# A change to a kernel

A Trainium2 kernel in Tile. Each change is traced through the code before it is run; then its result is given, and at the end why.

## The inputs

From the reference program:

~~~python
D_MODEL = 1024
BATCH = 1
SEQ = 1024
DEPTH = 1
A_HEADS = 8
A_KV_HEADS = 2
A_HEAD_DIM = 64
IDX_HEADS = 8
IDX_DIM = 64
TOPK_MAX = 256
B_HEADS = 8
B_HEAD_DIM = 64
A_WIDTH = A_HEADS * A_HEAD_DIM
B_WIDTH = B_HEADS * B_HEAD_DIM
MIX_WIDTH = A_WIDTH + B_WIDTH
A_KV_WIDTH = A_KV_HEADS * A_HEAD_DIM
IDX_Q_WIDTH = IDX_HEADS * IDX_DIM
IN_SPLITS = (A_WIDTH, A_KV_WIDTH, A_KV_WIDTH, IDX_Q_WIDTH, IDX_DIM, IDX_HEADS,
             B_WIDTH, B_WIDTH, B_WIDTH, B_HEADS)
IN_COLS = sum(IN_SPLITS)
Q_BLOCK = 128
N_GROUPS = 4
EXPERTS_PER_GROUP = 8
N_EXPERTS = N_GROUPS * EXPERTS_PER_GROUP
TOPK_EXPERT = 2
D_FF_EXPERT = D_MODEL // 4
N_MOD = 6
EPS = 1e-6
kernel_name = 'hymba_dsa_fox_hmoe_adaln_block'
_drawn_inputs = setup_inputs
def setup_inputs(seed: int = 0) -> dict:
    key = jax.random.key(seed)
    ks = jax.random.split(key, 20)
    f32 = jnp.float32
    nrm = lambda k, shape, s: jax.random.normal(k, shape, f32) * s
    return {
        'x': nrm(ks[0], (BATCH, SEQ, D_MODEL), 1.0),
        'c': nrm(ks[1], (BATCH, D_MODEL), 1.0),
        'w_ada': nrm(ks[2], (DEPTH, D_MODEL, N_MOD * D_MODEL), 0.5 * D_MODEL ** -0.5),
        'b_ada': nrm(ks[3], (DEPTH, N_MOD * D_MODEL), 0.01),
        'g_mix': 1.0 + nrm(ks[4], (DEPTH, D_MODEL), 0.01),
        'w_in': nrm(ks[5], (DEPTH, D_MODEL, IN_COLS), D_MODEL ** -0.5),
        'b_forget': jax.random.uniform(ks[6], (DEPTH, B_HEADS), f32, 1.0, 4.0),
        'g_out_a': 1.0 + nrm(ks[7], (DEPTH, A_WIDTH), 0.01),
        'g_out_b': 1.0 + nrm(ks[8], (DEPTH, B_WIDTH), 0.01),
        'w_out': nrm(ks[9], (DEPTH, MIX_WIDTH, D_MODEL), MIX_WIDTH ** -0.5),
        'g_ffn': 1.0 + nrm(ks[10], (DEPTH, D_MODEL), 0.01),
        'w_group': nrm(ks[11], (DEPTH, D_MODEL, N_GROUPS), D_MODEL ** -0.5),
        'b_group': nrm(ks[12], (DEPTH, N_GROUPS), 0.01),
        'w_router': nrm(ks[13], (DEPTH, N_GROUPS, D_MODEL, EXPERTS_PER_GROUP), D_MODEL ** -0.5),
        'b_router': nrm(ks[14], (DEPTH, N_GROUPS, EXPERTS_PER_GROUP), 0.01),
        'w_gate': nrm(ks[15], (DEPTH, N_EXPERTS, D_MODEL, D_FF_EXPERT), D_MODEL ** -0.5),
        'w_up': nrm(ks[16], (DEPTH, N_EXPERTS, D_MODEL, D_FF_EXPERT), D_MODEL ** -0.5),
        'w_down': nrm(ks[17], (DEPTH, N_EXPERTS, D_FF_EXPERT, D_MODEL), D_FF_EXPERT ** -0.5),
        'g_final': 1.0 + nrm(ks[18], (D_MODEL,), 0.01),
    }
def setup_inputs(seed=0):
    import zlib
    import numpy as np
    out = dict(_drawn_inputs(seed))
    spreads = {}
    factors = {'g_mix': 3.462,
     'g_out_a': 8.0,
     'g_out_b': 8.0,
     'g_ffn': 7.948,
     'b_group': 8.0,
     'b_router': 8.0,
     'g_final': 5.816}
    for name, (base, spread) in spreads.items():
        noise = np.random.default_rng([zlib.crc32(name.encode()), seed]).standard_normal(out[name].shape)
        drawn = base * np.exp(spread * noise) if base else spread * noise
        out[name] = __import__('jax').numpy.asarray(drawn.astype(out[name].dtype))
    for name, factor in factors.items():
        out[name] = (out[name] * factor).astype(out[name].dtype)
    return out
~~~

## The kernel

This version passes the check below. Parts that the changes do not touch are left out, as marked.

~~~python
from contextlib import ExitStack
import concourse.bass as bass
import concourse.tile as tile
from concourse import mybir
from concourse._compat import with_exitstack
from concourse.masks import make_identity
F32 = mybir.dt.float32
F32R = mybir.dt.float32r
BF = mybir.dt.bfloat16
I32 = mybir.dt.int32
U16 = mybir.dt.uint16
AF = mybir.ActivationFunctionType
OP = mybir.AluOpType
AX = mybir.AxisListType
D = 1024
L = 1024
NT = 8
# ... lines 18 to 22 left out
EPS = 1e-6
# ... lines 24 to 31 left out
def hymba_block(ctx: ExitStack, tc: tile.TileContext, x, c, w_ada, b_ada, g_mix, w_in, b_forget,
# ... lines 33 to 35 left out
    V, S, G, T, Q = nc.vector, nc.scalar, nc.gpsimd, nc.tensor, nc.sync
    dbg = dbg or {}
    const = ctx.enter_context(tc.tile_pool(name="const", bufs=1))
    upool = ctx.enter_context(tc.tile_pool(name="u", bufs=1))
    small = ctx.enter_context(tc.tile_pool(name="small", bufs=1))
    psum = ctx.enter_context(tc.tile_pool(name="psum", bufs=1, space=bass.MemoryType.PSUM))
    dram = ctx.enter_context(tc.tile_pool(name="dram", bufs=1, space=bass.MemoryType.DRAM))
    NU = 47
    def u(name, dt=F32, shape=(128, 1024)):
        return upool.tile(list(shape), dt, name=name, tag="u", bufs=NU)
# ... lines 46 to 49 left out
    at = {}
    ko = tc.keep_in_program_order
    def paced(i):
        return after(i, at["pace"]) if "pace" in at else i
    def mm(*a, **k):
        i = tc.keep_in_program_order(T.matmul(*a, **k))
        at["pe"] = i
        return i
# ... lines 58 to 61 left out
    def half(name, dt=F32, shape=(128, 512)):
        return small.tile(list(shape), dt, name=name, tag="half", bufs=3)
    def ps1(name, shape=(128, 512), dt=F32):
        return psum.tile(list(shape), dt, name=name, tag="p", bufs=4)
    def ps2(name, shape=(128, 1024), dt=F32):
        return psum.tile(list(shape), dt, name=name, tag="m", bufs=2)
    def sm(name, shape, dt=F32, bufs=2):
        return small.tile(list(shape), dt, name=name, tag=name, bufs=bufs)
# ... lines 70 to 89 left out
    identf = const.tile([128, 128], F32, name="identf")
# ... lines 91 to 97 left out
    G.affine_select(diag, diag, pattern=[[-1, 128]], compare_op=OP.is_ge, fill=-BIG, base=0,
                    channel_multiplier=1)
    diagT = const.tile([128, 128], BF, name="diagT")
    V.memset(diagT, 0.0)
    G.affine_select(diagT, diagT, pattern=[[1, 128]], compare_op=OP.is_ge, fill=-BIG, base=0,
                    channel_multiplier=-1)
    def rsqrt(dst, ssq, n, inv, pin=lambda i: i):
        v = sm("rs_v", [128, 8])
        a = sm("rs_a", [128, 8])
        b = sm("rs_b", [128, 8], I32)
        y = sm("rs_y", [128, 8])
        v, a, b, y = v[:, :n], a[:, :n], b[:, :n], y[:, :n]
        pin(V.tensor_scalar(v, ssq, inv, EPS, op0=OP.mult, op1=OP.add))
        pin(V.tensor_scalar(b, v.bitcast(I32), 1, None, op0=OP.logical_shift_right))
        pin(V.tensor_scalar(y.bitcast(I32), b, -1.0, float(0x5f3759df), op0=OP.mult, op1=OP.add))
        for k in range(3):
            pin(V.tensor_tensor(a, v, y, op=OP.mult))
            pin(V.scalar_tensor_tensor(a, a, -0.5, y, op0=OP.mult, op1=OP.mult))
            pin(V.scalar_tensor_tensor(dst if k == 2 else y, a, 1.5, y, op0=OP.add, op1=OP.mult))
# ... lines 117 to 127 left out
    def split(raw, name, shape=(128, 1024), eng=None, pin=False):
        hi = u(name + "h", F32R, shape)
        lo = u(name + "l", F32R, shape)
# ... lines 131 to 135 left out
    A = const.tile([128, 8], F32, name="A")
# ... lines 137 to 156 left out
        ko(S.activation(xt[i], xt[i], AF.Copy, scale=rs[:, i:i + 1]))
# ... lines 158 to 166 left out
    ko(S.activation(cs, ct, AF.Exp, scale=-1.0))
    V.tensor_scalar(cs, cs, 1.0, None, op0=OP.add)
# ... lines 169 to 198 left out
    for j in range(8):
        for q in range(4 if j == 7 else 1):
            sl = slice(q * 256, (q + 1) * 256) if j == 7 else slice(0, 1024)
# ... lines 202 to 212 left out
    def parts(raw, name, shape):
        hi, lo = u(name + "h", F32R, shape), u(name + "l", F32R, shape)
        ko(S.activation(hi, raw, AF.Copy))
        ko(V.tensor_tensor(lo, raw, hi.bitcast(F32), op=OP.subtract))
# ... lines 217 to 220 left out
    for k in range(NK):
        hi, lo, t = u(f"hh{k}", F32R), u(f"hl{k}", F32R), u("ht")
# ... lines 223 to 226 left out
        ko(S.activation(hi, xT[k], AF.Identity, scale=A[:, k:k + 1], bias=Sh[:, k:k + 1]))
        shift(k + 2)
        ko(V.tensor_tensor(lo, t, hi.bitcast(F32), op=OP.subtract))
# ... lines 230 to 237 left out
    PASSES = ((0, 0), (0, 1), (1, 0))
# ... lines 239 to 266 left out
        for hf in range(2):
# ... lines 268 to 285 left out
    for hf in range(2):
        sl = slice(hf * 512, (hf + 1) * 512)
# ... lines 288 to 300 left out
    def index_group(g, w=None):
        Q1 = {}
        for m in range(2):
# ... lines 304 to 306 left out
            for n0, n in ((256, 256), (512, 512)):
                sl = slice(n0, n0 + n)
# ... lines 309 to 319 left out
    def index_scores(Q1, i):
        w_ = (i + 1) * 128
# ... lines 322 to 351 left out
    for i in range(NT):
        T.transpose(p[:, i * 8:(i + 1) * 8], tz[64:72, i * 128:(i + 1) * 128], identf[64:72, 64:72])
# ... lines 354 to 356 left out
    def vtile(j, mark=None):
        t = u(f"VT{j}", shape=(128, 5, 192))
# ... lines 359 to 362 left out
    def vblock(j, t):
        b = j * NT + t
        return VT[b // 5][:, b % 5]
    def v_load(g):
        parts = []
        ng = sum(n for _, n in VG[g])
        kk = 1024 // ng
        for k0 in range(0, NK, kk):
# ... lines 371 to 375 left out
            parts.append(split(raw, "wv", (128, kk, ng), G, True))
        return kk, ng, parts
    def v_tile(g, wv, t, hook=None):
        kk, ng, parts = wv
        p = ps1("pvv")
        i = 0
        for k in range(NK):
            for a, b in PASSES:
                at["mm"] = T.matmul(p[:, :ng], hT[a][k][:, t * 128:(t + 1) * 128], parts[k // kk][b][:, k % kk, :],
# ... lines 385 to 388 left out
        for z in range(ng // 128):
            S.activation(vblock(2 * g + z, t).rearrange("p (h d) -> p h d", d=64)[:, 0:3:2],
                         p[:, z * 128:(z + 1) * 128].rearrange("p (h d) -> p h d", d=64), AF.Copy)
    VT = [vtile(j) for j in range(4)]
# ... lines 393 to 395 left out
    todo = list(range(NT))
    for i in range(2, NT):
# ... lines 398 to 402 left out
    for i in range(2, NT):
# ... lines 404 to 411 left out
    class Search:
        def __init__(self, tiles, signs):
            self.tiles, self.signs = tiles, signs
            n, z = len(tiles), tiles[0]
            self.cnt, self.need, self.low, self.a, self.b, self.lf = (
                const.tile([128, n], F32, name=f"{nm}{z}") for nm in ("cnt", "need", "low", "sga", "sgb", "lwf"))
            self.bits, self.top, self.g, self.li = (
                const.tile([128, n], I32, name=f"{nm}{z}") for nm in ("bits", "top", "flip", "lwi"))
# ... lines 420 to 426 left out
        def tally(self, i, src, thr, op=OP.is_ge):
            paced(V.tensor_scalar(mjunk[:, :(i + 1) * 128], src, thr, None, op0=op, op1=OP.add,
                                  accum_out=self.col(self.cnt, i)))
        def sign(self, i, src, scale):
            paced(S.activation(sjunk[:, :(i + 1) * 128], src, AF.Sign, bias=self.col(self.low, i), scale=scale,
                               accum_out=self.col(self.cnt, i)))
# ... lines 433 to 457 left out
        def update_signs(self, s):
            cnt, need, g = self.cnt, self.need, self.g
            if s == 0:
                for i in self.tiles:
                    w_ = 128.0 * (i + 1)
                    V.tensor_scalar(self.col(self.flag, i), self.col(cnt, i), w_, None, op0=OP.add)
                    V.tensor_scalar(self.col(need, i), self.col(cnt, i), -1.0, w_, op0=OP.mult, op1=OP.add)
# ... lines 465 to 511 left out
    sjunk = half("sjunk", BF, (128, 1024))
    finds = [Search(t, t[0] == 6) for t in GROUPS]
    def fthr(i):
        return next(f.col(f.bits.bitcast(F32), i) for f in finds if i in f.tiles)
# ... lines 516 to 535 left out
    def tick(n, mark=None):
        if mark is not None:
            at["pace"] = mark
        for _ in range(n):
            if next(steps, "end") == "end":
                return
    for j in range(4, 8):
        VT.append(vtile(j, mark))
# ... lines 544 to 553 left out
    for t in range(NT):
        v_tile(1, wv1, t, lambda: tick(1 + t % 2, at["mm"]))
    CU = u("CU", F32R)
    if True:
        R = slice(96, 104)
        z, a1 = u("fz"), u("fa")
        V.tensor_scalar(tz[R], tz[R], bfg[R], None, op0=OP.add)
        V.scalar_tensor_tensor(a1[R], tz[R], -1.0, tz[R], op0=OP.mult, op1=OP.max)
        S.activation(a1[R], a1[R], AF.Exp, scale=-1.0)
        S.activation(a1[R], a1[R], AF.Ln, bias=1.0)
        V.scalar_tensor_tensor(z[R], tz[R], 0.0, a1[R], op0=OP.min, op1=OP.subtract)
        V.tensor_tensor_scan(a1[R], ones[R, 0:1].to_broadcast([8, 1024]), z[R], 0.0, op0=OP.mult, op1=OP.add)
        dump("cum", a1[R])
        S.activation(CU[96:104], a1[R], AF.Copy)
        V.tensor_sub(CU[64:72], a1[R], CU[R].bitcast(F32))
        S.activation(CU[32:40], CU[R].bitcast(F32), AF.Copy, scale=-1.0)
        S.activation(CU[0:8], CU[64:72].bitcast(F32), AF.Copy, scale=-1.0)
    def proj_pair(w, cols, name, scale, beside=None):
        d = dram.tile([2, 128, L], F32, name=name)
        hi, lo = u("pjh", F32R), u("pjl", F32R)
        for hf in range(2):
            sl = slice(hf * 512, (hf + 1) * 512)
            p = proj_T(lambda k, a: w(k, a, cols), hf * 512, 512)
            S.activation(hi[:, sl], p, AF.Copy, scale=scale)
            V.scalar_tensor_tensor(lo[:, sl], p, scale, hi[:, sl].bitcast(F32), op0=OP.mult, op1=OP.subtract)
            if beside is None or not hf:
                tick(PT.pop(0), at["mm"])
            if beside:
                at["pe"] = at["pace"] = at["mm"]
                for f in beside[hf]:
                    f()
        Q.dma_start(d[0], hi.bitcast(F32))
        Q.dma_start(d[1], lo.bitcast(F32))
        return d
    QB, KB, QA = [None] * 4, [None] * 4, [None] * 4
    PT = [2] * 8 + [2] * 8 + [2] * 8
    for z in range(4):
        w, dst, g = wb, KB if z % 2 else QB, z // 2
        wb = load_b(z + 1) if z < 3 else load_k()
        for m in range(2):
            dst[g * 2 + m] = proj_pair(w, slice(m * 128, (m + 1) * 128), f"{'QK'[z % 2]}B{g}{m}", 1.0 if z % 2 else 0.125)
    madd, maskT = {}, {}
    mt = {}
    def mask_row(i):
        w_ = (i + 1) * 128
        thr = fthr(i)
        st = {}
        def above():
            st["ge"] = ge = u("ge", BF, (128, 2, 1024))
            st["gt"], st["eq"], st["need"] = ge[:, 0, :w_], ge[:, 1, :w_], sm("need", [128, 1])
            paced(V.tensor_scalar(st["gt"], score[i], thr, None, op0=OP.is_gt, op1=OP.add, accum_out=st["need"]))
# ... lines 605 to 607 left out
        def scan():
            st["pc"] = u("pc", shape=(128, w_))
            paced(V.tensor_tensor_scan(st["pc"], ones[:, 0:1].to_broadcast([128, w_]), st["eq"], 0.0, op0=OP.mult, op1=OP.add))
# ... lines 611 to 614 left out
        def big():
            if i // 2 not in mt:
                mt[i // 2] = u("madd", BF, (128, 2, 1024))
            madd[i] = mt[i // 2][:, i % 2, :w_]
# ... lines 619 to 621 left out
    def mask_col(kb):
        i0 = max(kb, 2)
        if kb % 2 == 0:
            mt[0] = u("maskT", BF, (128, 2, 1024))
        maskT[kb] = mt[0][:, kb % 2]
        p = ps1("pmt", (128, 1024), BF)
        for i in range(i0, NT):
            tr(p[:, i * 128:(i + 1) * 128], madd[i][:, kb * 128:(kb + 1) * 128], identb)
        S.activation(maskT[kb][:, i0 * 128:], p[:, i0 * 128:], AF.Copy)
        if kb < 2:
            paced(G.memset(maskT[kb][:, 0:256], 0.0))
            G.tensor_copy(maskT[kb][:, kb * 128:(kb + 1) * 128], diagT)
    MAIN = (slice(0, 64), slice(64, 128))
    OTHER = (slice(64, 128), slice(0, 64))
    E0 = (64, 0)
    qx, qy, kx, ky = [], [], [], []
    def operand_tiles(par):
        for lst, nm in ((qx, "qx"), (kx, "kx"), (qy, "qy"), (ky, "ky")):
            lst.append(u(f"{nm}{par}", F32R))
        for tl, n in ((qx[par], 2), (kx[par], 5)):
            paced(G.memset(tl[OTHER[par]].bitcast(F32), 0.0))
            G.memset(tl[E0[par]:E0[par] + n].bitcast(F32), 1.0)
    def cp(dst, src, q=None):
        (q or Q).dma_start(dst.bitcast(F32), src.bitcast(F32))
# ... lines 646 to 658 left out
    def max_steps(n):
# ... lines 660 to 662 left out
        def rows(i):
            if not mx:
                mx.append(sm("mx", [128, 8]))
            w_ = (i + 1) * 128
            p = ps2("pmax")
            plain = masked and i >= 2
            for n0 in range(0, w_, 512):
                m = min(512, w_ - n0)
                last = n0 + m == w_
                mm(p[:, n0:n0 + m], qx[par][:, i * 128:(i + 1) * 128], kx[par][:, n0:n0 + m],
                   start=True, stop=plain or not last)
                if last and not plain:
                    mm(p[:, i * 128:w_], identb, diag, start=False, stop=True)
            if plain:
                V.tensor_tensor_reduce(mjunk[:, :w_], p[:, :w_], madd[i], 1.0, NEG, OP.add, OP.max,
                                       accum_out=mx[0][:, i:i + 1])
            else:
                V.tensor_reduce(mx[0][:, i:i + 1], p[:, :w_], AX.X, OP.max)
        def finish():
            p = ps1("pmt2")
            tr(p[0:8, 0:128], mx[0], identf)
            mr = sm("mr", [8, 128], F32R, bufs=1)
            S.activation(mr, p[0:8, 0:128], AF.Copy, scale=-1.0)
            cp(qx[par][e + 4:e + 5], mr)
        return [((i + 1) * 0.11 + 0.2, lambda i=i: rows(i)) for i in range(NT)], finish
    def score_steps(n, P):
        par, masked = n % 2, n >= 8
        tl = {}
        def block(hf, kb):
            q0 = max(kb * 128, hf * 512)
            m = (hf + 1) * 512 - q0
            p = ps1("pst")
            free = not masked and q0 != kb * 128
            mm(p[:, :m], kx[par][:, kb * 128:(kb + 1) * 128], qx[par][:, q0:q0 + m], start=True, stop=False)
            mm(p[:, :m], ky[par][:, kb * 128:(kb + 1) * 128], qy[par][:, q0:q0 + m], start=False, stop=free)
            if masked:
                mm(p[:, :m], identb, maskT[kb][:, q0:q0 + m], start=False, stop=True)
            elif not free:
                mm(p[:, :128], identb, diagT, start=False, stop=True)
            if hf == 0:
                slot = (0, 0), (0, 512), (1, 0), (0, 896)
            else:
                slot = (0, 0), (0, 512), (1, 0), (1, 512), (2, 0), (2, 512), (3, 0), (2, 896)
            i, off = slot[kb]
            if (hf, i) not in tl:
                tl[hf, i] = u("P")
            P[hf, kb] = tl[hf, i][:, off:off + m], q0
            S.activation(P[hf, kb][0], p[:, :m], AF.Exp)
        return [((hf + 1) * 512 - max(kb * 128, hf * 512), lambda hf=hf, kb=kb: block(hf, kb))
                for hf in range(2) for kb in range(4 * hf + 4)]
    O = {}
    DEN = {}
    def otile(g, hf, z):
        return O[g, hf, z // 2][:, z % 2]
    def value_steps(n, P):
        j, par = (n % 8) // 2, n % 2
        g, blk, h = (1, 1 + j, 2 * j + par) if n < 8 else (0, 0, j + 4 * par)
        z, row = h // 2, MAIN[h % 2]
        cols = slice(0, 128) if par == 0 else slice(64, 192)
        po = {}
        def step(hf, kb):
            if kb == 0:
                po[hf] = ps1("po")
                if (g, hf, z // 2) not in O:
                    O[g, hf, z // 2] = u(f"O{g}{hf}", shape=(128, 2, 512))
                if (g, z) not in DEN:
                    DEN[g, z] = u("den")
            pt, q0 = P[hf, kb]
            mm(po[hf][:, q0 - hf * 512:], vblock(blk, kb)[:, cols], pt, start=(kb == 0), stop=(kb == 4 * hf + 3))
            if kb == 4 * hf + 3:
                S.activation(DEN[g, z][row, hf * 512:(hf + 1) * 512], po[hf][OTHER[par]], AF.Copy)
                S.activation(otile(g, hf, z)[row], po[hf][MAIN[par]], AF.Copy)
        return [((hf + 1) * 512 - max(kb * 128, hf * 512), lambda hf=hf, kb=kb: step(hf, kb))
                for hf in range(2) for kb in range(4 * hf + 4)]
    def normalise(g, z):
        den = DEN[g, z]
        st = {}
        def guess():
            st["r"] = r = u("rden")
            paced(S.activation(r, den, AF.Ln))
            S.activation(r, r, AF.Exp, scale=-1.0)
        def one():
            paced(V.tensor_tensor(den, den, st["r"], op=OP.mult))
        def two():
            paced(V.scalar_tensor_tensor(st["r"], den, 2.0, st["r"], op0=OP.subtract, op1=OP.mult))
        def times(hf):
            o = otile(g, hf, z)
            paced(V.scalar_tensor_tensor(o, o, -1.0, st["r"][:, hf * 512:(hf + 1) * 512], op0=OP.mult, op1=OP.mult))
        return [guess, one, two, lambda: times(0), lambda: times(1)]
# ... lines 752 to 754 left out
    def norm_steps(g, z, more=None):
        sq = []
        def squares():
            sq.append(u("osq", shape=(128, 2, 512)))
            for hf in range(2):
                paced(S.activation(sq[0][:, hf], otile(g, hf, z), AF.Square))
            if more is not None:
                paced(G.tensor_add(sq[0], sq[0], more[0]))
        def sums():
            p = ps1("psqc")
            for i in range(NT):
                mm(p[:, i:i + 1], sq[0][:, i // 4, (i % 4) * 128:(i % 4 + 1) * 128], ones[:, 0:1], start=True, stop=True)
            V.tensor_copy(ssq4[:, g, z], p[:, 0:8])
        squares.sq = sq
        return squares, sums
    def group_norm(g):
        t = sm("ssqt", [128, 8])
# ... lines 772 to 775 left out
        rsqrt(ro[:, g], t, 8, 1.0 / 512)
    def group_split(g, hf, jj):
        t = O[g, hf, jj]
        hi, lo = u("oh", F32R, (128, 2, 512)), u("ol", F32R, (128, 2, 512))
        paced(S.activation(hi, t, AF.Copy))
        V.tensor_sub(lo, t, hi.bitcast(F32))
        OH[g, hf, jj] = hi, lo
    held = {}
    def prep(n):
# ... lines 785 to 795 left out
        else:
# ... lines 797 to 801 left out
            sl = held["sl"]
            fill_q(par, QA[j])
            cp(qx[par][e + 2:e + 3], sl[h:h + 1], G)
            cp(qx[par][e + 3:e + 4], sl[32 + h:33 + h], G)
            fill_cross(par, QA[j], KA if n < 10 else None)
    def positions():
        pos = u("pos", F32R)
        ip = u("ip", I32)
        paced(G.iota(ip, pattern=[[1, 1024]], base=0, channel_multiplier=0))
        V.tensor_copy(pos, ip)
        sl, isl = u("sl", F32R), u("isl", I32)
        G.iota(isl[0:8, :], pattern=[[0, 1024]], base=126 << 23, channel_multiplier=-(1 << 23))
        V.tensor_copy(sl[0:8], isl[0:8].bitcast(F32))
        V.scalar_tensor_tensor(sl[32:40], pos[0:8].bitcast(F32), -1.0, isl[0:8].bitcast(F32),
                               op0=OP.mult, op1=OP.mult)
        held["pos"], held["sl"] = pos, sl
    def merge(streams, extra=()):
        todo = []
        for k, ((lo, hi), steps) in enumerate(streams):
            tot = sum(c for c, _ in steps) or 1.0
            t = 0.0
            for c, f in steps:
                todo.append((lo + (hi - lo) * (t + 0.5 * c) / tot, k, f))
                t += c
        todo += [(t, len(streams), f) for t, f in extra]
        for _, _, f in sorted(todo, key=lambda z: z[:2]):
# ... lines 828 to 831 left out
    def out_weights(g, j):
        raw = u("wor")
        paced(Q.dma_start(raw, dap(w_out, (g * 512 + j * 128) * D, [[D, 128], [1, D]])))
# ... lines 835 to 838 left out
    def router_weights():
# ... lines 840 to 842 left out
        for k in range(NK):
            mm(p[:, 0:36], sfb[:, k], wr[:, k], start=(k == 0), stop=(k == NK - 1))
        V.tensor_add(br, br, p[:, 0:36])
        V.tensor_tensor(wr, wr, late["afc"][:, :, None].to_broadcast([128, 8, 36]), op=OP.mult)
    def router_loads():
        paced(Q.dma_start(wr[:, :, 0:4], dap(w_group, 0, [[4, 128], [512, 8], [1, 4]])))
        for g in range(4):
            Q.dma_start(wr[:, :, 4 + 8 * g:12 + 8 * g], dap(w_router, g * 8192, [[8, 128], [1024, 8], [1, 8]]))
        Q.dma_start(br[:, 0:4], dap(b_group, 0, [[0, 128], [1, 4]]))
        Q.dma_start(br[:, 4:36], dap(b_router, 0, [[0, 128], [1, 32]]))
    MW = (0, 0.95)
    ROWS = {4: (7, 2), 5: (6, 3), 6: (5, 4)}
    def side(n):
        def spread(steps, lo, hi):
            return [(lo + (hi - lo) * (k + 0.5) / len(steps), f) for k, f in enumerate(steps)]
        r = []
        if n < 4:
            r += spread([lambda: tick(1, at["pe"])] * (3, 3, 3, 3)[n], 0, 0.9)
        if n == min(ROWS):
            for _ in steps:
                pass
        if n in ROWS:
            r += spread([f for i in ROWS[n] for f in mask_row(i)], *MW)
        if n == 5:
            r.append((0.3, positions))
        if n == 7:
            r += spread([lambda k=k: mask_col(k) for k in range(8)], 0.1, 1)
        if n in (8, 10, 12, 14):
            sec, nm = {8: (2, "gm"), 10: (3, "sf"), 12: (4, "af"), 14: (5, "gf")}[n]
            adds, fin = ada_steps(sec, nm)
            r += spread(adds, 0, 0.95)
            held["fin"] = fin
        if n in (9, 11, 13, 15):
            r.append((0.35, held.pop("fin")))
        if n in (10, 11):
            for z in (0, 1) if n == 10 else (2, 3):
                sq, su = norm_steps(1, z, held.get("sq"))
                held["sq"] = sq.sq
                r.append((0.1 + 0.4 * (z % 2), sq))
                if z == 3:
                    held.pop("sq")
                    held["su"] = su
        if n == 12:
            r += [(0.1, held.pop("su")), (0.2, lambda: group_norm(1))]
        if n == 13:
            r += spread([lambda hf=hf, jj=jj: group_split(1, hf, jj) for hf in range(2) for jj in range(2)], 0, 0.9)
        if n == 14:
            sq, su = norm_steps(0, 0)
            r.append((0.1, sq))
            sq, su = norm_steps(0, 2, sq.sq)
            r += [(0.3, sq), (0.8, su)]
        if n == 13:
            r.append((0.5, router_loads))
        if n == 14:
            r.append((0.6, router_weights))
# ... lines 898 to 902 left out
    def ada_steps(sec, name):
# ... lines 904 to 912 left out
        def finish():
            row = u(name)
            for hf in range(2):
                p = ps1("prow")
                mm(p, ones, acc[:, hf * 512:(hf + 1) * 512], start=True, stop=True)
                S.activation(row[:, hf * 512:(hf + 1) * 512], p, AF.Copy)
            late[name] = row
            if name in ("sf", "af"):
                p = ps1("pcol")
                for k in range(NK):
                    mm(p[:, k:k + 1], acc[:, k * 128:(k + 1) * 128], ones[:, 0:1], start=True, stop=True)
                col = const.tile([128, 8], F32, name=name + "c")
                if name == "sf":
# ... lines 926 to 931 left out
    KA = proj_pair(lambda k, a, sl: g2s[a][:, k, sl], slice(0, 128), "KA", 1.0)
    for m in range(4):
        if m == 2:
            rows, finish = max_steps(0)
            rows = [f for _, f in rows]
# ... lines 937 to 941 left out
        QA[m] = proj_pair(w, slice(m % 2 * 128, (m % 2 + 1) * 128), f"QA{m}", 0.125, beside)
# ... lines 943 to 951 left out
    at["pace"] = at["pe"] = at["mm"]
    after(S.preload_act_table_set("natural_log_exp_and_others"), at["mm"])
    if True:
# ... lines 955 to 957 left out
        for n in range(17):
            streams = []
            if n < 16:
                PP[n] = {}
                streams.append(((0.07, 0.65) if n else (0.25, 0.85), score_steps(n, PP[n])))
            if n:
                streams.append(((0, 1), value_steps(n - 1, PP[n - 1])))
            if n + 1 < 16:
                rows, finish = max_steps(n + 1)
                streams.append(((0.15, 0.65) if n else (0, 0.5), rows))
            extra = side(n)
            if n + 1 < 16:
                extra.append((0.75, finish))
            if n + 2 < 16:
                extra.append((0.79 if n else 0.9, lambda n=n: prep(n + 2)))
# ... lines 973 to 975 left out
            if n and n <= 8 and (n - 1) % 2:
                norm.append((1, (n - 1) // 2))
            if n - 1 in (10, 11, 14, 15):
                norm.append((0, {10: 0, 11: 2, 14: 1, 15: 3}[n - 1]))
        for f in normalise(*norm.pop()):
            f()
    sf, af, gf = (late[k] for k in ("sf", "af", "gf"))
    bro = u("bro")
    after(Q.dma_start(bro, dap(g_ffn, 0, [[0, 128], [1, D]])), at["pe"])
    V.scalar_tensor_tensor(af, af, 1.0, bro, op0=OP.add, op1=OP.mult)
    h2d = dram.tile([L, D], F32, name="h2d")
    x2d = dram.tile([L, D], F32, name="x2d")
    lg4 = const.tile([128, NT, 4], F32, name="lg4")
    lg32 = const.tile([128, NT, 32], F32, name="lg32")
    x2 = []
    def out_part(i, g, mid=None):
        if g:
            x2.append(u("x2"))
            paced(Q.dma_start(x2[i], dap(x, i * 128 * D, [[D, 128], [1, D]])))
        xi = x2[i]
        th, io = i // 4, (i % 4) * 128
        both = ps2("pout2") if g and i < 2 else None
        for hf in range(2):
            sl = slice(hf * 512, (hf + 1) * 512)
            p = ps1("pout") if both is None else both[:, sl]
            n = 0
            for z in range(4):
                hl = OH[g, th, z // 2]
                for a, b in PASSES:
                    at["out", i] = mm(p, hl[a][:, z % 2, io:io + 128], wo[g, z][b][:, sl], start=(n == 0), stop=(n == 11))
                    n += 1
            if mid and not hf:
                mid()
            if both is None:
                V.scalar_tensor_tensor(xi[:, sl], p, ro[:, g, i:i + 1], xi[:, sl], op0=OP.mult, op1=OP.add)
        if both is not None:
            V.scalar_tensor_tensor(xi, both, ro[:, g, i:i + 1], xi, op0=OP.mult, op1=OP.add)
        at["pace"] = at["pe"]
    fixed = {}
    def fix(name, dt=F32R, shape=(128, 1024)):
        if name not in fixed:
            fixed[name] = u(name, dt, shape)
        return fixed[name]
    r2s = const.tile([128, NT], F32, name="r2s")
    HT = {}
    H2V = ()
    def ffn_tile(i):
        xi = x2[i]
        h2t, h2p, sq = fix(f"h2t{i % 2}", F32), fix(f"y{i % 2}", F32, (128, 8, 128)), sm("sq1", [128, 1])
        S.activation(h2p, xi.rearrange("q (k p) -> q k p", k=8), AF.Square, accum_out=sq)
        G.tensor_mul(h2t, xi, af)
        rsqrt(r2s[:, i:i + 1], sq, 1, 1.0 / D)
        a, b = (t.rearrange("q (p k) -> q p k", k=8) for t in (h2t, sf))
        h2q = h2p.rearrange("q k p -> q p k")
        if i in H2V:
            V.scalar_tensor_tensor(h2q, a, r2s[:, i:i + 1], b, op0=OP.mult, op1=OP.add)
        else:
            S.activation(h2t, h2t, AF.Copy, scale=r2s[:, i:i + 1])
            G.tensor_tensor(h2q, a, b, op=OP.add)
        def put():
            Q.dma_start(h2d[i * 128:(i + 1) * 128], h2p.rearrange("q k p -> q (k p)"))
            Q.dma_start(x2d[i * 128:(i + 1) * 128], xi)
        return put
    def turn(i):
        p = ps2("ph2")
        for k in range(NK):
            tr(p[:, k * 128:(k + 1) * 128], x2[i][:, k * 128:(k + 1) * 128], identf)
        HT[i] = fix(f"xg{i % 2}", F32)
        S.activation(HT[i], p, AF.Copy)
    def logits(i):
        xT = HT[i]
        p = ps1("plg")
        for k in range(NK):
            mm(p[:, 0:36], xT[:, k * 128:(k + 1) * 128], wr[:, k], start=(k == 0), stop=(k == NK - 1))
        V.scalar_tensor_tensor(lg4[:, i], p[:, 0:4], r2s[:, i:i + 1], br[:, 0:4], op0=OP.mult, op1=OP.add)
        V.scalar_tensor_tensor(lg32[:, i], p[:, 4:36], r2s[:, i:i + 1], br[:, 4:36], op0=OP.mult, op1=OP.add)
    def const_iota(name, pattern, cm, base=0):
        n = 1
        for _, k in pattern:
            n *= k
        ti = half("ioi", I32, (128, n))
        G.iota(ti, pattern=pattern, base=base, channel_multiplier=cm)
        tf = const.tile([128, n], F32, name=name)
        V.tensor_copy(tf, ti)
# ... lines 1060 to 1064 left out
    G.affine_select(tri, tri, pattern=[[1, 128]], compare_op=OP.is_gt, fill=0.0, base=0, channel_multiplier=-1)
    V.memset(onesb, 1.0)
    ent = const.tile([128, NT, 2, 4], I32, name="ent")
    G.memset(ent, 0)
    G.iota(ent[:, :, :, 0], pattern=[[128, NT], [0, 2]], base=0, channel_multiplier=1)
    entf = ent.bitcast(F32)
    val = const.tile([128, NT, 2, 2], F32, name="val")
    V.tensor_scalar(val[:, :, :, 0], ent[:, :, :, 0], float(-FAR), None, op0=OP.add)
    places = const_iota("places", [[1, 128]], 0)
    ohs = const.tile([128, NT, 32], BF, name="ohs")
    slot = const.tile([128, NT, 2], I32, name="slot")
# ... lines 1076 to 1079 left out
    oh = mjunk.bitcast(F32).rearrange("p (t c e) -> p t c e", t=NT, c=2)
    gb = const.tile([128, NT], F32, name="gb")
    m12 = const.tile([128, NT, 2], F32, name="m12")
    pos = const.tile([128, NT, 2], F32, name="pos")
    def select(i):
        r, b, em = sm("r", [128, 32], bufs=4), sm("rb", [128, 1], bufs=4), sm("em", [128, 32], bufs=4)
# ... lines 1086 to 1105 left out
    def selects(i0, n):
        s = slice(i0, i0 + n)
        two, b = half("rem", shape=(128, 2, 4, 32)), sm("bn", [128, n], bufs=1)
# ... lines 1109 to 1114 left out
        r4 = sm("r4", [128, n, 4], bufs=1)
        yield V.tensor_reduce(g, lg4[:, s], AX.X, OP.max)
        yield from first(r4, lg4[:, s], 4, g)
        yield V.tensor_tensor(r4, r4, bc(b, 4), op=OP.is_lt)
# ... lines 1119 to 1129 left out
    def weigh(i0, n, B):
        s = slice(i0, i0 + n)
        ge, pg = sm("ge", [128, n, 4], bufs=1), sm("pg", [128, n], bufs=1)
        d, e1 = sm("dm", [128, n], bufs=1), sm("e1", [128, n], bufs=1)
        def group():
            yield V.tensor_tensor(ge, lg4[:, s], bc(gb[:, s], 4), op=OP.subtract)
            yield S.activation(ge, ge, AF.Exp)
            yield None
            yield V.tensor_reduce(pg, ge, AX.X, OP.add)
            yield V.reciprocal(pg, pg)
        def pair():
            yield V.tensor_tensor(d, m12[:, s, 1], m12[:, s, 0], op=OP.subtract)
            yield S.activation(d, d, AF.Exp)
            yield None
            yield V.tensor_scalar(e1, d, 1.0, None, op0=OP.add)
            yield V.reciprocal(e1, e1)
            yield V.tensor_tensor(val[:, s, 0, 1], e1, pg, op=OP.mult)
            yield V.tensor_tensor(val[:, s, 1, 1], val[:, s, 0, 1], d, op=OP.mult)
            for c_ in range(2):
                yield V.tensor_tensor(B[:, :, c_], oh[:, s, c_][:, :, :, None].to_broadcast([128, n, 32, 2]),
                                      val[:, s, c_][:, :, None, :].to_broadcast([128, n, 32, 2]), op=OP.mult)
        return group(), pair()
    def count_pairs(i0, n):
        p = ps1("pcnt", (128, n, 32))
        for i in range(i0, i0 + n):
            mm(p[:, i - i0], tri, ohs[:, i], start=True, stop=(i == 0))
            for j in range(i):
                mm(p[:, i - i0], onesb, ohs[:, j], start=False, stop=(j == i - 1))
        return p
    def place(i0, n, p, A):
        todo = [(i, c_) for i in range(n) for c_ in range(2)]
        for i, c_ in todo:
            yield V.tensor_tensor_reduce(sm("q", [128, 32]), oh[:, i0 + i, c_], p[:, i], 1.0, 0.0, OP.mult, OP.add,
                                         accum_out=pos[:, i0 + i, c_:c_ + 1])
        for i, c_ in todo:
            yield V.tensor_scalar(A[:, i, c_], places, pos[:, i0 + i, c_:c_ + 1], None, op0=OP.is_equal)
    def tables(n):
        if n > 1:
            a, b = (fix(f"raw{RING - k}", F32) for k in (2, 1))
        else:
            t = half("AB")
            a, b = t[:, 0:256], t[:, 256:384]
        return (a[:, 0:n * 256].rearrange("p (n c q) -> p n c q", n=n, c=2),
                b[:, 0:n * 128].rearrange("p (n c e v) -> p n c e v", n=n, c=2, v=2))
    def run(*gens, pin=False):
        gens = list(gens)
        while gens:
            for g in list(gens):
                try:
                    i = next(g)
                except StopIteration:
                    gens.remove(g)
                    continue
                if pin and i is not None:
                    ko(i)
    def behind(k, gen):
        for _ in range(k):
            yield None
        yield from gen
    def enter(i0, A, B, tiles):
        if i0 + tiles[0] == 0:
            at["tab"] = ps1("ptab", (128, NE, 2))
        for i in tiles:
            for c_ in range(2):
                mm(at["tab"], A[:, i, c_], B[:, i, c_], start=(i0 + i + c_ == 0), stop=(i0 + i + c_ == NT))
        if i0 + tiles[-1] == NT - 1:
            V.tensor_scalar(tab, at["tab"][:, :, 0], float(FAR), None, op0=OP.add)
            V.tensor_copy(tabf, at["tab"][:, :, 1])
    def entries():
        e_ = half("eslot", shape=(128, NT, 2, 32))
        sl_ = sm("sl", [128, NT, 2], bufs=1)
        ko(V.tensor_tensor(e_, oh, eidx[:, None, None, :].to_broadcast([128, NT, 2, 32]), op=OP.mult))
        ko(V.tensor_reduce(sl_, e_, AX.X, OP.add))
        ko(V.scalar_tensor_tensor(slot, pos, 32.0, sl_, op0=OP.mult, op1=OP.add))
        ko(V.tensor_copy(entf[:, :, :, 2], val[:, :, :, 1]))
# ... lines 1205 to 1209 left out
    tiles = iter(enumerate(order))
    LOADS = {-5: 4, -1: 6, 2: 4, 3: 6, 4: 0, 5: 0, 6: 4}
    def load_tiles(n, mark):
        for _ in range(n):
            k, (e, j) = next(tiles, (0, (NE, 0)))
            if e == NE:
                return
            t = fix(f"raw{k % RING}", F32)
            if j < 4:
                src = dap((w_gate, w_up)[j % 2], e * D * FF + j // 2 * 4 * FF, [[8 * FF, 128], [1, 4 * FF]])
            else:
                src = dap(w_down, e * D * FF + (j - 4) * D, [[2 * D, 128], [1, D]])
# ... lines 1222 to 1227 left out
    puts, LATER, LAST = [], 7, (0, 0, 6)
    for i in range(NT):
        out_part(i, 1)
        if i == 1:
            squares3()
        if i == 2:
            sums()
        if i == 3:
            sums3()
            group_norm(0)
        if i == 4:
            for jj in range(2):
                group_split(0, 0, jj)
        if i == SP1:
            for jj in range(2):
                group_split(0, 1, jj)
        load_tiles(LOADS.get(i - 8, 0), at["out", i])
    for i in range(NT):
        out_part(i, 0, (lambda: turn(i - 1)) if i else None)
        puts.append(ffn_tile(i))
        if i < LATER:
            puts.pop(0)()
        load_tiles(LOADS.get(i, 0), at["out", i])
        if i:
            logits(i - 1)
        if i == 7:
            turn(7)
        if i in (4, 6):
            run(selects(*{4: (0, 4), 6: (4, 2)}[i]))
        if i in (5, 7):
            i0, n = {5: (0, 4), 7: (4, 2)}[i]
            A, B = tables(n)
            p = count_pairs(i0, n)
            run(place(i0, n, p, A))
            run(*weigh(i0, n, B))
        if i == 6:
            enter(0, A, B, (0, 1, 2, 3))
    load_tiles(LAST[0], at["out", 7])
    for f in puts:
        f()
    load_tiles(RING - 2 - LAST[0] - sum(LOADS.values()), at["out", 7])
    first6, then6 = select(6)
    run(first6, pin=True)
    run(then6, pin=True)
    logits(7)
    p = count_pairs(6, 1)
    enter(4, A, B, (0, 1))
    load_tiles(LAST[1], at["out", 7])
    A1, B1 = tables(1)
    A2, B2 = tables(1)
    first7, then7 = select(7)
    group6, pair6 = weigh(6, 1, B1)
    run(first7, behind(1, group6), behind(2, pair6), behind(4, place(6, 1, p, A1)), pin=True)
    enter(6, A1, B1, (0,))
    group7, pair7 = weigh(7, 1, B2)
    run(then7, pair7, group7, pin=True)
    p = count_pairs(7, 1)
    run(place(7, 1, p, A2), pin=True)
    enter(7, A2, B2, (0,))
    xgs = [fix("xg0"), fix("xg1")]
    for t in xgs:
        G.memset(t, 0.0)
    XG, XS, AS, GU, DN, AV, PG, PY = [{} for _ in range(8)]
    def gather(e):
        XG[e] = xgs[e % 2]
        return ko(G.indirect_dma_start(out=XG[e], out_offset=None, in_=h2d,
                                       in_offset=bass.IndirectOffsetOnAxis(ap=tab[:, e:e + 1], axis=0),
                                       bounds_check=L - 1, oob_is_err=False))
    def refill(n):
        load_tiles(n, at["gu"])
    def both(hi, lo, w):
        ko(S.activation(hi, w, AF.Copy))
        ko(V.tensor_tensor(lo, w, hi.bitcast(F32), op=OP.subtract))
    def split_gu(e, j):
        GU[e] = [[fix(f"wgu{k}{n}", F32R, (128, 2, 2, 256)) for n in "hl"] for k in range(4)]
        w = raw[e][j].rearrange("p (k f c) -> p k f c", k=2, f=2)
        for k in range(2):
            hi, lo = GU[e][j // 2 * 2 + k]
            both(hi[:, j % 2], lo[:, j % 2], w[:, k])
    def split_dn(e):
        hi, lo = fix("wd0h"), fix("wd0l")
        both(hi, lo, raw[e][4])
        DN[e] = hi, lo, raw[e][5]
    def tokens_T(e):
        xg = XG.pop(e)
        p = XS[e] = ps2("pxt")
        for k in range(NK):
            tr(p[:, k * 128:(k + 1) * 128], xg[:, k * 128:(k + 1) * 128], identf)
    def tokens(e):
# ... lines 1317 to 1319 left out
        xh, xl = fix("xh"), fix("xl")
        ko(S.activation(xh, p, AF.Copy))
        ko(V.tensor_sub(xl, p, xh.bitcast(F32)))
        XS[e] = xh, xl
    def gate_up(e):
# ... lines 1325 to 1327 left out
        for k in range(NK):
            for a, b in PASSES:
                at["gu"] = mm(pg, xs[a][:, k * 128:(k + 1) * 128], gu[k // 2][b][:, :, k % 2], start=(n == 0), stop=(n == 23))
                n += 1
        PG[e] = pg
    def act(e):
        pg = PG.pop(e)
        sg = half("sg", shape=(128, 256))
        ko(S.activation(sg, pg[:, 0:256], AF.Silu))
        AV[e] = half("at", shape=(128, 2, 128))
# ... lines 1338 to 1340 left out
    def act_T(e):
        av = AV.pop(e)
        p = ps1("pat")
        for k in range(2):
            tr(p[:, k * 128:(k + 1) * 128], av[:, k], identf)
        AS[e] = p
    def act_split(e):
        p = AS[e]
        hl, af = half("ahl", F32R, (128, 2, 128)), fix("af", F32, (128, 2, 128))[:, e % 2]
        ko(S.activation(hl[:, 0], p[:, 0:128], AF.Copy))
        ko(V.tensor_sub(hl[:, 1], p[:, 0:128], hl[:, 0].bitcast(F32)))
        ko(S.activation(af, p[:, 128:256], AF.Copy))
        AS[e] = hl, af
    def down_proj(e):
        hl, af = AS.pop(e)
        *wd, w1 = DN.pop(e)
        p = PY[e] = ps2("py")
        for hf in range(2):
            sl = slice(hf * 512, (hf + 1) * 512)
            for n, (a, b) in enumerate(PASSES):
                mm(p[:, sl], hl[:, a], wd[b][:, sl], start=(n == 0), stop=False)
            mm(p[:, sl], af, w1[:, sl], start=False, stop=True)
    def scatter(e, at_=None):
        y = fix(f"y{e % 2}").rearrange("q k p -> q (k p)")
        at_ = tab[:, e:e + 1] if at_ is None else at_
        return G.indirect_dma_start(out=x2d, out_offset=bass.IndirectOffsetOnAxis(ap=at_, axis=0),
                                    in_=y, in_offset=None, bounds_check=L - 1, oob_is_err=False, compute_op=OP.add)
    def store(e):
        p = PY.pop(e)
        y = fix(f"y{e % 2}").rearrange("q k p -> q (k p)")
        ko(V.tensor_tensor(y, p, gf, op=OP.mult))
        if e < NE - 1:
            ko(scatter(e))
        else:
# ... lines 1375 to 1378 left out
            for hf in range(2):
                sl = slice(hf * 512, (hf + 1) * 512)
                ko(S.activation(yh[:, sl], y[:, sl], AF.Copy))
                ko(V.tensor_sub(yl[:, sl], y[:, sl], yh[:, sl].bitcast(F32)))
            YS[e] = yh, yl
    def where(e):
        tn, fn = sm("tn", [128, EARLY + 1], bufs=1), sm("fn", [128, 2], bufs=1)
# ... lines 1386 to 1392 left out
        for j, (name, op) in enumerate((("late", OP.is_lt), ("early", OP.is_ge))):
            ko(V.tensor_scalar(fn[:, j:j + 1], tn, EARLY * 128 - 0.5, float(FAR), op0=op, op1=OP.mult))
            ko(V.tensor_tensor(fn[:, j:j + 1], fn[:, j:j + 1], tn, op=OP.add))
            OW[name] = sm(name, [128, 1], I32, bufs=1)
# ... lines 1397 to 1399 left out
    def totals():
        mxf = const.tile([128, 1], F32, name="mxf")
        p = ps1("ptot")
        for i in range(NT):
            mm(p[:, 0:NE], onesb, ohs[:, i], start=(i == 0), stop=(i == NT - 1))
# ... lines 1405 to 1408 left out
    YS, OW, X2, XL, O = [{} for _ in range(5)]
    EARLY = 4
    sqf, vf, yf, nf = (const.tile([128, NT], F32, name=n) for n in ("sqf", "vf", "yf", "nf"))
# ... lines 1412 to 1414 left out
    def add_last(i):
        e = NE - 1
        p = ps2("pf")
        for hf in range(2):
            sl = slice(hf * 512, (hf + 1) * 512)
            for a in range(2):
                mm(p[:, sl], OW[e][:, i * 128:(i + 1) * 128], YS[e][a][:, sl], start=(a == 0), stop=(a == 1))
        ko(V.tensor_tensor(X2[i], X2[i], p, op=OP.add))
        square(i)
    def square(i, pool=None):
        O[i] = u("of")
        ko(S.activation(O[i], X2[i], AF.Square, accum_out=sqf[:, i:i + 1]))
        if i in (POOL if pool is None else pool):
            ko(G.tensor_mul(O[i], X2[i], bfin))
    def mean(i, n):
        ko(V.tensor_scalar(vf[:, i:i + n], sqf[:, i:i + n], 1.0 / D, EPS, op0=OP.mult, op1=OP.add))
# ... lines 1431 to 1434 left out
        ko(V.tensor_tensor(a, v, y, op=OP.mult))
        ko(V.scalar_tensor_tensor(a, a, -0.5, y, op0=OP.mult, op1=OP.mult))
        ko(V.scalar_tensor_tensor(y, a, 1.5, y, op0=OP.add, op1=OP.mult))
    POOL = (0, 2, 4)
    def last_norm(i, pool=POOL):
        if i in pool:
            ko(S.activation(O[i], O[i], AF.Copy, scale=yf[:, i:i + 1]))
        else:
            ko(V.scalar_tensor_tensor(O[i], X2[i], yf[:, i:i + 1], bfin, op0=OP.mult, op1=OP.mult))
        Q.dma_start(dap(out, i * 128 * D, [[D, 128], [1, D]]), O[i])
# ... lines 1445 to 1449 left out
    for e in range(NE):
# ... lines 1451 to 1484 left out
        else:
            bfin = u("bfin")
            for hf in range(2):
                p = ps1("pbf")
                for k in range(4):
                    i = 24 + hf * 4 + k
                    mm(p[:, k * 128:(k + 1) * 128], identf[0:32, i:i + 1].to_broadcast([32, 128]), vt, start=True, stop=True)
                ko(S.activation(bfin[:, hf * 512:(hf + 1) * 512], p, AF.Copy))
# ... lines 1493 to 1496 left out
    at["root"] = ko(S.preload_act_table_set("sqrt_and_others"))
    for i in range(EARLY, NT):
# ... lines 1499 to 1527 left out
    with tc.If(most > 128):
# ... lines 1529 to 1536 left out
        V.tensor_scalar(ext, tot, 128.5, None, op0=OP.is_ge)
# ... lines 1538 to 1540 left out
        V.tensor_tensor(base, end, ext, op=OP.subtract)
# ... lines 1542 to 1553 left out
        bs, of = fv(6)[:, 0:16], fv(7)[:, 0:16]
        V.tensor_reduce(bs, w3, AX.X, OP.add)
        V.scalar_tensor_tensor(of, bs, -1.0, kf, op0=OP.add, op1=OP.add)
        V.scalar_tensor_tensor(of, of, 128.0, pf, op0=OP.mult, op1=OP.add)
        V.tensor_scalar(kf, kf, 0.5, float(FAR), op0=OP.is_lt, op1=OP.mult)
        V.tensor_tensor(of, of, kf, op=OP.add)
        V.tensor_copy(fi[:, 3], of)
        prev = []
        for i in range(NT):
            for c_ in range(2):
# ... lines 1564 to 1569 left out
                prev.append(d)
# ... lines 1571 to 1577 left out
        V.tensor_tensor(w4, w4, w5, op=OP.mult)
# ... lines 1579 to 1589 left out
        wt_ = [[u("ovw") for _ in range(6)] for _ in range(2)]
        xT, y = u("ovx"), u("ovy")
        px, py = ps2("pxt"), ps2("py")
        pg, pa = ps1("pgu"), ps1("pat")
        sg, av, ah = half("sg", shape=(128, 256)), half("at", shape=(128, 2, 128)), half("ah", shape=(128, 256))
        for o in range(NO):
# ... lines 1596 to 1600 left out
            for n, wt in enumerate((w_gate, w_up, w_down)):
# ... lines 1602 to 1605 left out
            for k in range(NK):
                T.transpose(px[:, k * 128:(k + 1) * 128], xg[:, k * 128:(k + 1) * 128], identf)
            S.activation(xT, px, AF.Copy)
# ... lines 1609 to 1617 left out
            for k in range(2):
                T.transpose(pa[:, k * 128:(k + 1) * 128], av[:, k], identf)
            S.activation(ah, pa[:, 0:256], AF.Copy)
# ... lines 1621 to 1624 left out
            S.activation(y, py, AF.Copy)
# ... lines 1626 to 1629 left out
        for i in range(NT):
            fetch(i)
            square(i, ())
        mean(0, NT)
        roots(0, NT)
        for i in range(NT):
# ... lines 1636 to 1639 left out
def kernel(**inputs):
# ... lines 1641 to 1647 left out
    for name in _INS:
        a = _np.ascontiguousarray(inputs[name])
        arrays[f"in_{name}_dram"] = a
        args.append(nc.dram_tensor(f"in_{name}_dram", a.shape, _mybir.dt.from_np(a.dtype), kind="ExternalInput").ap())
    for i, (shape, dtype) in enumerate(_OUTS):
        dt = _mybir.dt.from_np(_np.dtype(dtype))
        args.append(nc.dram_tensor(f"out_{i}_dram", shape, dt, kind="ExternalOutput").ap())
# ... lines 1655 to 1659 left out
~~~

## The check

Each version is built for the chip and then run in the instruction-level simulator with its race detector on. The run must end, and the outputs must be finite and agree with the reference within bounds. A version can fail by a data race, a semaphore race, a deadlock, NaN or inf, wrong values, a read of memory that it has not written, or a refusal by the build. The simulator fills memory that was never written with NaN and refuses most reads of bytes that still belong to an earlier tile. Tile gives a tile its slot at its first write; tiles of one tag take their slots in the order in which the code first writes them, while other ready work may be reordered; a deadlock over slots is found when the kernel is built. The race detector takes semaphore waits and drains, with what follows from them, as order. Queue order serves between TensorE's matmuls and transposes, except in the row-tile case below; on another engine it does not order a compute instruction's write after an earlier compute instruction's read, whatever the distance. It also counts as data races, when nothing orders them, two engines on one PSUM bank and 32-partition quadrant, reads included; two matmuls from different row tiles of one tiling mode into one bank and quadrant; and two Pool instructions in which different Q7 cores both read or both write the same 16 partitions, the cores being counted from each operand's start partition. A wait on an engine's compute instruction covers its earlier compute instructions. Most reads of SBUF or PSUM bytes last written under another tensor's name are refused, padding included.

## Change 1, to the kernel above

~~~diff
--- before.py
+++ after.py
@@ -708,8 +708,25 @@
                 tl[hf, i] = u("P")
             P[hf, kb] = tl[hf, i][:, off:off + m], q0
             S.activation(P[hf, kb][0], p[:, :m], AF.Exp)
+            if hf and (i, off) in SPLIT[n]:
+                w_ = off + m
+                t, hi = tl[hf, i], u("Ph", F32R)
+                S.activation(hi[:, :w_], t[:, :w_], AF.Copy)
+                lo = t.bitcast(F32R)
+                V.tensor_sub(lo[:, :w_], t[:, :w_], hi[:, :w_].bitcast(F32))
+                for b, a in ((kb - 1, slice(0, 512)), (kb, slice(off, w_))):
+                    P[hf, b] = (hi[:, a], lo[:, a]), P[hf, b][1]
         return [((hf + 1) * 512 - max(kb * 128, hf * 512), lambda hf=hf, kb=kb: block(hf, kb))
                 for hf in range(2) for kb in range(4 * hf + 4)]
+    SPLIT = [()] * 8 + [((0, 512), (1, 512)), ((0, 512), (1, 512), (2, 512))] * 4
+    VA = []
+    def split_values():
+        for k in range(2):
+            hi, lo = (u(nm, F32R, (128, 5, 192)) for nm in ("vah", "val"))
+            w_ = 5 - 2 * k
+            S.activation(hi[:, :w_], VT[k][:, :w_], AF.Copy)
+            V.tensor_sub(lo[:, :w_], VT[k][:, :w_], hi[:, :w_].bitcast(F32))
+            VA.append((hi, lo))
     O = {}
     DEN = {}
     def otile(g, hf, z):
@@ -728,7 +745,13 @@
                 if (g, z) not in DEN:
                     DEN[g, z] = u("den")
             pt, q0 = P[hf, kb]
-            mm(po[hf][:, q0 - hf * 512:], vblock(blk, kb)[:, cols], pt, start=(kb == 0), stop=(kb == 4 * hf + 3))
+            o = po[hf][:, q0 - hf * 512:]
+            if isinstance(pt, tuple):
+                va = VA[kb // 5]
+                for k, (a, b) in enumerate(PASSES):
+                    mm(o, va[a][:, kb % 5, cols], pt[b], start=(kb + k == 0), stop=False)
+            else:
+                mm(o, vblock(blk, kb)[:, cols], pt, start=(kb == 0), stop=(kb == 4 * hf + 3))
             if kb == 4 * hf + 3:
                 S.activation(DEN[g, z][row, hf * 512:(hf + 1) * 512], po[hf][OTHER[par]], AF.Copy)
                 S.activation(otile(g, hf, z)[row], po[hf][MAIN[par]], AF.Copy)
@@ -865,6 +888,8 @@
             r += spread([f for i in ROWS[n] for f in mask_row(i)], *MW)
         if n == 5:
             r.append((0.3, positions))
+        if n == 6:
+            r.append((0.5, split_values))
         if n == 7:
             r += spread([lambda k=k: mask_col(k) for k in range(8)], 0.1, 1)
         if n in (8, 10, 12, 14):
~~~

### Trace

1. Hunks in order.
 - `block`: for `hf` = 1, at listed slots, a new `u("Ph", F32R)` (tag "u", 4 KiB) takes the rounded exponentials. `lo` overwrites the P tile in place through `t.bitcast(F32R)`. Two P entries become tuples.
 - `SPLIT`, `VA`, `split_values`: four more "u" tiles, `vah`/`val` twice, 5·192·4 = 3840 B each.
 - `value_steps`: three F32R matmuls per split block into the same `po` bank, in place of one fp32 matmul.
 - `side`: `split_values` at n = 6, position 0.5.

2. Are the `SPLIT` indices right? Its length is 8 + 2·4 = 16, for n = 0..15. Even n from 8 have (0,512) and (1,512); odd n also have (2,512). For `hf` = 1 the slots give kb = 1, 3, 5.
 - kb = 1: `off` = 512, m = 512, `w_` = 1024. The pair is kb 0 at 0:512 and kb 1 at 512:1024.
 - kb = 5: q0 = 640, m = 384, `w_` = 896. The pair is kb 4 at 0:512 and kb 5 at 512:896.
 - kb = 7 later writes 896:1024 of the same P tile as plain F32. Those bytes are outside both split slices, and `hi` there is never read.

3. Is anything read unwritten in `VA`? For k = 0 all five blocks of `VT[0]` are copied. For k = 1, `w_` = 3, so blocks 5, 6 and 7 of `VT[1]`. For n ≥ 8, `blk` = 0, and the highest split kb is 5, giving `VA[1][..][:, 0]`. The fill of the middle columns of VT is in lines left out, but the same columns were the old operand of `vblock(blk, kb)[:, cols]`. `VA` is filled during n = 6 and first read by `value_steps(8)`, issued at n = 9.

4. Are the flags right? For kb = 0, k = 0, `start=(kb + k == 0)` is true once. With kb = 0, k = 1 or 2 it accumulates over the same 512 columns. Every split has `stop=False`; the plain kb = 7 block closes with `stop=(kb == 4 * hf + 3)`. The Trainium skill says a matmul without the first flag adds where the bit is set, and only one group uses this bank.

5. Values: `PASSES` pairs `va[a]` with `pt[b]`: high·high, high·low, low·high. Only low·low is dropped, as in the projections. `V.tensor_sub(lo, t, hi)` reads and writes the same addresses element for element, after the Scalar copy of `t`. Both inputs and the output are SBUF tiles starting at partition 0. Both matmul operands are F32R and written through F32R views. No numerical fault results.

6. Orders: Tile sees the copy, the in-place subtraction and the matmuls on the same tiles and adds the waits. P entries are replaced during step n, and `value_steps(n - 1, PP[n - 1])` reads them in the next iteration, so no stale plain slice is used. No unordered pair appears.

7. Do the slots suffice? `NU = 47` is unchanged, while "u" gains four long-lived tiles and several Ph per head. Live tiles at n = 14, at the first write of P tile (1,3), near position 0.61:
 - `VT[0]`, `VT[1]`: 2, still needed by hf 0 and the unsplit blocks.
 - `madd`: at most 1 at this point, read by `rows` for n = 15. `maskT`: 4.
 - `qx`, `qy`, `kx`, `ky`, two parities: 8.
 - O for g = 0: 4. `OH` for g = 1: 8, after `group_split` at n = 13.
 - DEN for z = 1 and 3: 2. `osq` until `sums` at 0.8: 1.
 - `sf` and `af` rows: 2.
 That is 32 before any P.

8. P tiles at that point: step weights are 1280 for hf 0 and 3328 for hf 1. At 0.61 of 4608, 2811 units are done, so hf 1 blocks kb 0..2 are past. Head 13 still holds P tiles 1, 2, 3; head 14 holds 2 + 4. That makes 9, so the old kernel is at 41, plus `gm` and left-out temporaries of `ada_steps`. It fits 47.

9. The new tiles: VA 4; Ph of head 13 (odd, three), of which two remain; Ph of head 14, two. That is 8, so 49 before any left-out tile. Head 13 at n = 13 is similar: a sum of 41 becomes 49.

10. Is a sum over 47 in program order surely a deadlock? Not quite. Ready work may run ahead, so matmuls of `value_steps` may retire head 13's tiles while an Exp waits for a slot. But `mm` is kept in program order, and the intervening `pst` banks use tag "p" with `bufs=4`, one of them held by `po`.

11. That allowance at an earlier point, tile (1,0)→(1,1) of head 14 near 0.39: head 13 holds four P and three Ph; head 14 needs five. With 33, as two `madd` tiles are still to be read here, + 4 VA that is 49. Blocked Exps hold three `pst` banks beside `po`; before that, values kb 1 at 0.444 can run and free P tile 0 and its Ph, two slots. 49 − 2 = 47, and `gm` makes 48, still above 47. The next `pst` (kb 3, at 0.457) needs a fifth bank and stops the tensor stream, so kb 2 and kb 3 values cannot follow. Left-out tiles only raise the count.

12. Weighing: indices, flags, dtypes and orders close. The riskiest access is the first write of `u("Ph", F32R)` and the P tile after it, with slot demand above 47 in iterations 13 and 14. Reordering could rescue it if the real lifetimes are shorter than counted, since some schedule lines are left out. The forecast is a slot deadlock found at build, with passing as the main alternative.

Verdict before the run: it deadlocks (chance of passing: 43 in 100).

### Result

The version deadlocked.

~~~text
DeadlockException: Deadlock detected!
Tile pst_5081 (needed by I-5082, InstMatmult from kernel.py::55) is waiting for a slot of tag 'p' of pool 'psum' (bufs=4); all of that tag's slots are held by po_5018, pst_5054, pst_5066, pst_5075.
Tile P_5058 (needed by I-5059, InstActivation from kernel.py::710) is waiting for a slot of tag 'u' of pool 'u' (bufs=47); all of that tag's slots are held by O00_4410, O00_4571, O01_4473, O01_4643, O10_3118, O10_3727, O11_3182, O11_3801, P_4843, P_4872, P_4893, P_4940, P_4964, P_4999, P_5030, Ph_4857, Ph_4882, Ph_5015, Ph_5047, VT0_703, VT1_705, acc_4920, den_4411, den_4572, gm_4477, kx0_2763, kx1_2875, ky0_2765, ky1_2877, madd_3649, madd_3717, madd_3976, maskT_4067, maskT_4141, maskT_4191, maskT_4235, qx0_2762, qx1_2874, qy0_2764, qy1_2876, rden_4983, sf_4817, sl_3791, vah_3983, vah_3987, va [cut]
If the tiles on a line above must be live at the same time, raise bufs= for their tag or give some of them another tag.
  line 1680, in kernel: with _tile.TileContext(nc) as tc:
~~~

## Trying a fix

Steps 9 and 11 found it; it strikes one iteration earlier, at n = 12: P_5058 lacks one of 47 "u" slots, while po_5018 and three pst tiles fill "p" (4). The list is cut after vah_3987. Repair must shed VA tiles, delay group 1's OH and shorten score/value overlap.

~~~diff
--- before.py
+++ after.py
@@ -722,9 +722,9 @@
     VA = []
     def split_values():
-        for k in range(2):
-            hi, lo = (u(nm, F32R, (128, 5, 192)) for nm in ("vah", "val"))
-            w_ = 5 - 2 * k
-            S.activation(hi[:, :w_], VT[k][:, :w_], AF.Copy)
-            V.tensor_sub(lo[:, :w_], VT[k][:, :w_], hi[:, :w_].bitcast(F32))
+        vh, vl = (u(nm, F32R, (128, 5, 192)) for nm in ("vah", "val"))
+        v = VT[1].bitcast(F32R)
+        for t, hi, lo in ((VT[0], vh, vl), (VT[1][:, 0:1], v[:, 3:4], v[:, 4:5])):
+            S.activation(hi, t, AF.Copy)
+            V.tensor_sub(lo, t, hi.bitcast(F32))
             VA.append((hi, lo))
     O = {}
@@ -910,5 +910,5 @@
         if n == 12:
             r += [(0.1, held.pop("su")), (0.2, lambda: group_norm(1))]
-        if n == 13:
+        if n == 16:
             r += spread([lambda hf=hf, jj=jj: group_split(1, hf, jj) for hf in range(2) for jj in range(2)], 0, 0.9)
         if n == 14:
@@ -985,7 +985,7 @@
             if n < 16:
                 PP[n] = {}
-                streams.append(((0.07, 0.65) if n else (0.25, 0.85), score_steps(n, PP[n])))
+                streams.append(((0.15, 0.75) if n else (0.25, 0.85), score_steps(n, PP[n])))
             if n:
-                streams.append(((0, 1), value_steps(n - 1, PP[n - 1])))
+                streams.append(((0, 0.9), value_steps(n - 1, PP[n - 1])))
             if n + 1 < 16:
                 rows, finish = max_steps(n + 1)
~~~

Block 5's halves move into VT[1] blocks 8 and 9, dead after heads 0 and 1, saving two slots. Value kb 3, at 0.60, now retires its pair before score kb 4, at 0.617; n = 12 counts about 45 of 47. Splitting group 1 at n = 16 saves four slots in iterations 13 to 15. Scores still end before prep at 0.79. Left-out tiles and a later fault that the deadlock hid remain the risks. Chance of passing: 72 in 100.

The patched version was refused by the build.

~~~text
DOES NOT COMPILE: [INTERNAL_ERROR] [NCC_INLA001] Unhandled exception with message: === BIR verification failed ===
Reason: Instruction output is consumed by FP32r matmult I-4454 but is not rounded to FP32r
Instruction: I-4308
Opcode: Activation
Instruction Source: (Activation: I-4308)Source Kernel "kernel:"File "kernel.py",line 710
Output index: 0
Argument AP:
Access Pattern: [[1024,128],[1,512]]
Offset: 0
Memory Location: {P_4307}@SB<0,195520>(128x4096)#Internal DebugInfo: <P_4307||[128, 1024]>
[cut]
~~~

### A second try, on top of the first

The deadlock is gone; the run shows a second fault that it hid. The verifier names Activation I-4308 from line 710, the Exp, writing 512 elements of P_4307 unrounded, while FP32r matmult I-4454 consumes that location; the message is cut. `lo = t.bitcast(F32R)` in the change sets this off: the subtraction overwrites the Exp's bytes with rounded ones, but the Exp still counts as their producer. The first patch repeats the slip by putting block 5's halves into VT[1], which `v_tile` had filled as F32. Every operand of an FP32r matmul therefore needs a tile that only rounding writes fill: a separate `Pl`, and one F32R tile for block 5's two halves. Plain kb 7 must leave slot (2, 896), so that the raw tile dies after the subtraction.

~~~diff
--- before.py
+++ after.py
@@ -703,5 +703,5 @@
                 slot = (0, 0), (0, 512), (1, 0), (0, 896)
             else:
-                slot = (0, 0), (0, 512), (1, 0), (1, 512), (2, 0), (2, 512), (3, 0), (2, 896)
+                slot = (0, 0), (0, 512), (1, 0), (1, 512), (2, 0), (2, 512), (3, 0), (3, 256)
             i, off = slot[kb]
             if (hf, i) not in tl:
@@ -711,7 +711,6 @@
             if hf and (i, off) in SPLIT[n]:
                 w_ = off + m
-                t, hi = tl[hf, i], u("Ph", F32R)
+                t, hi, lo = tl[hf, i], u("Ph", F32R), u("Pl", F32R)
                 S.activation(hi[:, :w_], t[:, :w_], AF.Copy)
-                lo = t.bitcast(F32R)
                 V.tensor_sub(lo[:, :w_], t[:, :w_], hi[:, :w_].bitcast(F32))
                 for b, a in ((kb - 1, slice(0, 512)), (kb, slice(off, w_))):
@@ -723,6 +722,6 @@
     def split_values():
         vh, vl = (u(nm, F32R, (128, 5, 192)) for nm in ("vah", "val"))
-        v = VT[1].bitcast(F32R)
-        for t, hi, lo in ((VT[0], vh, vl), (VT[1][:, 0:1], v[:, 3:4], v[:, 4:5])):
+        v = u("vam", F32R, (128, 2, 192))
+        for t, hi, lo in ((VT[0], vh, vl), (VT[1][:, 0:1], v[:, 0:1], v[:, 1:2])):
             S.activation(hi, t, AF.Copy)
             V.tensor_sub(lo, t, hi.bitcast(F32))
~~~

All split operands now come only from Scalar and Vector writes in F32R, so the verifier's complaint should vanish. VA costs one slot more, and a raw P tile stands beside Ph and Pl until the subtraction: about 47 for a moment at n = 12. A wait there should resolve, since value kb 3 at 0.60 frees two slots before score kb 4. Left-out tiles in iterations 13 and 14 are the main risk. Chance of passing: 73 in 100.

The patched version passed the check.

The pass confirms that the two patches together cure both faults, in the check and not on a chip. All splits stay. "Shorten score/value overlap" is false: the score window still lies inside the value window, and the scores only come later against the values of the head before. No hunk was tested alone: "Repair must" is too strong, since moving `group_split` spares nothing at n = 12. In iteration 13 that move saves one slot more after each split, and the full four only after the last, at 0.79. "Every operand" is false: `qx` also takes `memset` through `bitcast(F32)`. The refusal names only a P tile, so `VT[1]` as a second fault is untested.

## Why change 1 failed

The slot rule comes from the code: `bufs=NU`, `bufs=4` and `mm` in program order; the message prints the two waits, and the code links them. At n = 12 the value matmul of kb 3 (0.667), which would free a P tile and a Ph of head 11, comes after the score of kb 7 (0.642), which waits for a bank. Before the change the passing kernel's demand fitted the 47 slots.

The second rule comes from the build's verifier: an activation whose output an FP32r matmul consumes has to round it, and a later rounded overwrite did not satisfy it. Before the change only plain fp32 matmuls read P.

On a chip. The build stops while the instructions are being ordered, so no program exists and nothing reaches a chip.

The trace in hindsight. The forecast was right. Steps 9 and 10 decided it: the slot count and the chain through four "p" banks. The place was off. Step 7 counts "`OH` for g = 1: 8" and step 12 names iterations 13 and 14, but the printed holders still include the four O tiles of group 1, with `gm_4477`, `acc_4920` and `rden_4983`. That points to n = 12, before `group_split` begins at n = 13. `P_5058` is then the third hf 1 tile of head 12, written at kb 4, and `pst_5081` belongs to kb 7. Whether the failing version would also have stopped in iterations 13 and 14 no run shows.

Step 11's bank count is false: with the Exp of kb 2 blocked, the `pst` of kb 2, 3 and 4 fill the three banks beside `po`, so the fifth bank is needed at kb 5 (0.577), not at kb 3, and the value matmul of kb 2 (0.556) can still run. It frees nothing, because kb 3 (0.667) shares its P tile and Ph, so the conclusion stands.

Step 5 missed the second fault. It says "Both matmul operands are F32R and written through F32R views", but `lo` is the P tile, which the Exp had first written as F32. Step 12's "indices, flags, dtypes and orders close" is false with it, as to the dtypes.

To carry over. When a change adds tiles to a tag with a fixed slot count, count the live tiles at each stage of the software pipeline. Then follow whether the work that frees them sits behind a slot, here a PSUM bank, that the blocked writer must drain. When a tile is reused in place as an FP32r operand, check its earlier writers too, not only the last one.
